# A change to a kernel

A Trainium2 kernel in Tile for eight cores. Each change is traced through the code before it is run; then its result is given, and at the end why.

## The inputs

From the reference program:

~~~python
D_MODEL = 2048
BATCH = 1
SEQ = 256
DEPTH = 1
GRID_W = 64
CTX_LEN = 256
SSM_HEADS = 32
SSM_HEAD_DIM = 64
D_SSM = SSM_HEADS * SSM_HEAD_DIM
SSM_GROUPS = 8
D_STATE = 128
CONV_W = 5
CHUNK = 128
D_CONV_CH = D_SSM + 2 * SSM_GROUPS * D_STATE
ATTN_HEADS = 16
KV_HEADS = 4
HEAD_DIM = 128
D_ATTN = ATTN_HEADS * HEAD_DIM
D_KV = KV_HEADS * HEAD_DIM
ROPE_THETA = 10000.0
Q_BLOCK = 128
D_FF = -(-(8 * D_MODEL) // (3 * 256)) * 256
N_MOD = 6
EPS = 1e-6
PROJ_SIZES = (D_SSM, D_CONV_CH, 2 * SSM_HEADS, D_ATTN, D_KV, D_KV, 2 * D_MODEL)
D_IN = sum(PROJ_SIZES)
kernel_name = 'hybrid_ssd_gqa_prefix_dit_block'
_drawn_inputs = setup_float32
def setup_float32(seed: int = 0) -> dict:
    key = jax.random.key(0)
    ks = jax.random.split(key, 24)
    f32 = jnp.float32
    def nrm(k, shape, fan_in, gain=1.0):
        return jax.random.normal(k, shape, f32) * (gain * fan_in ** -0.5)
    dt0 = jnp.exp(jax.random.uniform(ks[9], (DEPTH, 2, SSM_HEADS), f32,
                                     minval=float(np.log(1e-3)), maxval=float(np.log(1e-1))))
    dt_bias = dt0 + jnp.log(-jnp.expm1(-dt0))
    a_log = jnp.log(jax.random.uniform(ks[10], (DEPTH, 2, SSM_HEADS), f32, minval=1.0, maxval=16.0))
    return {
        'x': jax.random.normal(ks[0], (BATCH, SEQ, D_MODEL), f32),
        'c': jax.random.normal(ks[1], (BATCH, D_MODEL), f32),
        'ctx': jax.random.normal(ks[2], (BATCH, CTX_LEN, D_MODEL), f32),
        'c_ctx': jax.random.normal(ks[3], (D_MODEL,), f32),
        'w_mod': nrm(ks[4], (DEPTH, D_MODEL, N_MOD * D_MODEL), D_MODEL, 0.5),
        'b_mod': 0.02 * jax.random.normal(ks[5], (DEPTH, N_MOD * D_MODEL), f32),
        'norm1': 1.0 + 0.05 * jax.random.normal(ks[6], (DEPTH, D_MODEL), f32),
        'w_in': nrm(ks[7], (DEPTH, D_MODEL, D_IN), D_MODEL),
        'conv_w': nrm(ks[8], (DEPTH, CONV_W, D_CONV_CH), CONV_W),
        'conv_b': 0.02 * jax.random.normal(ks[11], (DEPTH, D_CONV_CH), f32),
        'dt_bias': dt_bias,
        'a_log': a_log,
        'd_skip': 1.0 + 0.1 * jax.random.normal(ks[12], (DEPTH, SSM_HEADS), f32),
        'ssm_norm': 1.0 + 0.05 * jax.random.normal(ks[13], (DEPTH, D_SSM), f32),
        'q_norm': 1.0 + 0.05 * jax.random.normal(ks[14], (DEPTH, HEAD_DIM), f32),
        'k_norm': 1.0 + 0.05 * jax.random.normal(ks[15], (DEPTH, HEAD_DIM), f32),
        'w_ssm_br': nrm(ks[16], (DEPTH, D_SSM, D_MODEL), D_SSM),
        'w_attn_br': nrm(ks[17], (DEPTH, D_ATTN, D_MODEL), D_ATTN),
        'w_o': nrm(ks[18], (DEPTH, D_MODEL, D_MODEL), D_MODEL),
        'norm2': 1.0 + 0.05 * jax.random.normal(ks[19], (DEPTH, D_MODEL), f32),
        'w_ffn_in': nrm(ks[20], (DEPTH, D_MODEL, 2 * D_FF), D_MODEL),
        'w_ffn_out': nrm(ks[21], (DEPTH, D_FF, D_MODEL), D_FF),
    }
def setup_float32(seed=0):
    import zlib
    import numpy as np
    out = dict(_drawn_inputs(seed))
    spreads = {}
    factors = {'ctx': 3.717,
     'norm1': 4.533,
     'conv_b': 8.0,
     'd_skip': 8.0,
     'ssm_norm': 6.292,
     'q_norm': 8.0,
     'k_norm': 8.0,
     'norm2': 3.816}
    for name, (base, spread) in spreads.items():
        noise = np.random.default_rng([zlib.crc32(name.encode()), seed]).standard_normal(out[name].shape)
        drawn = base * np.exp(spread * noise) if base else spread * noise
        out[name] = __import__('jax').numpy.asarray(drawn.astype(out[name].dtype))
    for name, factor in factors.items():
        out[name] = (out[name] * factor).astype(out[name].dtype)
    return out
def setup_inputs():
    return {k: jnp.asarray(v).astype(jnp.bfloat16) for k, v in setup_float32(0).items()}
~~~

## The kernel

This version passes the check below. Parts that the changes do not touch are left out, as marked.

~~~python
import contextlib
import ml_dtypes
import numpy as np
import concourse.bass as bass
from concourse import mybir
F32 = mybir.dt.float32
BF = mybir.dt.bfloat16
F16 = mybir.dt.float16
I32 = mybir.dt.int32
AF = mybir.ActivationFunctionType
ALU = mybir.AluOpType
C8 = ("core_a", "core_b", "hbm")
GROUPS = [list(range(8))]
EPS = 1e-6
KB = 1024
# ... lines 16 to 40 left out
def kernel(tc, ins, outs):
    nc = tc.nc
    out = outs[0]
    V, S, G, T, Q = nc.vector, nc.scalar, nc.gpsimd, nc.tensor, nc.sync
# ... lines 45 to 48 left out
    pidv = nc.vector.partition_id()
# ... lines 50 to 67 left out
    with tc.sbuf_pool(name="w", bufs=1) as wp, tc.sbuf_pool(name="act", bufs=1) as ap, \
            tc.sbuf_pool(name="tmp", bufs=2) as tp, tc.psum_pool(name="pmm", bufs=4) as pm, \
            tc.psum_pool(name="ptr", bufs=2) as pt, tc.psum_pool(name="psm", bufs=2) as ps:
        def mm():
            return pm.tile([128, 512], F32, tag="mm", name="mmt")
        negh = ap.tile([128, 5], F32, name="negh")
        V.memset(negh[:, 0:4], -0.5)
        V.memset(negh[:, 4:5], -1.0)
        def rsq(o, i, n):
            w = o.shape[-1]
            V.tensor_scalar(o, i, n * EPS, None, op0=ALU.add)
            G.tensor_tensor(o, o, negh[:, 0:w], op=ALU.pow)
        def rsqv(o, i, n, sc):
            nt = tp.tile([128, 4], F32, tag="nt", name="nt")
            x, y, t = nt[:, 0:1], nt[:, 1:2], nt[:, 2:3]
            V.tensor_scalar(x, i, n * EPS, None, op0=ALU.add)
            V.tensor_scalar(y.bitcast(I32), x.bitcast(I32), 1, None, op0=ALU.logical_shift_right)
            V.tensor_scalar(y.bitcast(I32), y.bitcast(I32), -1.0, float(0x5F3759DF), op0=ALU.mult, op1=ALU.add)
            V.tensor_scalar(x, x, -0.5, None, op0=ALU.mult)
            for it_ in range(3):
                V.scalar_tensor_tensor(t, y, x, y, op0=ALU.mult, op1=ALU.mult)
                V.scalar_tensor_tensor(y if it_ < 2 else o, t, 1.5, y, op0=ALU.add, op1=ALU.mult)
            if sc != 1.0:
                V.tensor_scalar(o, o, sc, None, op0=ALU.mult)
        def sig2(o, num, th):
            V.scalar_tensor_tensor(o, th, 1.0, num, op0=ALU.add, op1=ALU.mult)
        def sm():
            return ps.tile([128, 512], F32, tag="sm", name="smt")
        sent = []
        SYNC = mybir.DependencyInfo(mybir.DependencyClass.Sync, mybir.DependencyReason.DATA)
        ET = mybir.EngineType
        def after(ins_, on):
            tc.add_manual_dep(ins_.ins, on.ins.name, SYNC, reason="pace")
        def ld(dst, src, depth=2, on=None):
            ins_ = Q.dma_start(out=dst, in_=src)
            if depth and len(sent) >= depth:
                after(ins_, sent[-depth])
            if on is not None:
                after(ins_, on)
            sent.append(ins_)
        trib = ap.tile([128, 6, 128], BF, name="trib")
        sva = wp.tile([128, 128], BF, offset=129 * KB + 512, name="sva")
        svb = wp.tile([128, 128], BF, offset=129 * KB + 768, name="svb")
        svc = wp.tile([64, 128], BF, offset=130 * KB, name="svc")
        svd = wp.tile([4, 128], BF, offset=136 * KB + 256, name="svd")
        svn = wp.tile([14, 128], BF, offset=136 * KB, name="svn")
        xc = ap.tile([128, 4, 256], BF, name="xc")
        S.dma_start(out=xc[:, 2:4, :], in_=ins["x"][0, :, :].rearrange("(t p) n -> p t n", p=128))
        S.dma_start(out=sva[0:16, :], in_=ins["c"][0, :].rearrange("(k p) -> k p", p=128))
        S.dma_start(out=sva[16:32, :], in_=ins["c_ctx"][:].rearrange("(k p) -> k p", p=128))
        S.dma_start(out=xc[:, 0:2, :], in_=ins["ctx"][0, :, :].rearrange("(t p) n -> p t n", p=128))
        S.dma_start(out=trib[:, 5, :], in_=tri_d[:, 1, :])
        S.dma_start(out=svn[0:2, :], in_=ins["norm1"][0, :].rearrange("(j p) -> j p", p=128))
        rope = ap.tile([128, 2, 128], F32, name="rope")
        dtb = ap.tile([128, 8], BF, name="dtb")
        alg = ap.tile([128, 8], BF, name="alg")
        dsk = ap.tile([128, 4], BF, name="dsk")
        qkn = ap.tile([128, 2, 128], BF, name="qkn")
        wm1 = wp.tile([128, 16, 2, 256], BF, offset=76 * KB, name="wm1")
        wmod = ins["w_mod"][0, :, :].rearrange("(k p) (i n) -> p k i n", p=128, i=6)
        win = ins["w_in"][0, :, :].rearrange("(k p) n -> p k n", p=128)
        def load_cols(dst, c0, pidexpr, n, nsplit=1, on=None, depth=4):
            st = 16 // nsplit
            for kk in range(nsplit):
# ... lines 132 to 138 stand in the diff
        with tc.manual_schedule(engines={ET.SP}):
            for kh in range(4):
                if kh == 2:
                    for j in range(2):
                        Q.dma_start(out=svn[2 + 6 * j:8 + 6 * j, :], in_=bmr[:, bass.ds(pid * 256 + 128 * j, 128)])
                for i in range(2):
                    ld(wm1[:, kh * 4:kh * 4 + 4, i, :], wmod[:, kh * 4:kh * 4 + 4, i, bass.ds(pid * 256, 256)], depth=4)
            load_cols(wx[:, :, 0:256], 2048, pid * 256, 256, 2, depth=4)
            Q.dma_start(out=svb[:], in_=ins["conv_w"][0, 0:4, :].rearrange("w (k p) -> (w k) p", p=128))
            Q.dma_start(out=svc[0:32, :], in_=ins["conv_w"][0, 4, :].rearrange("(k p) -> k p", p=128))
            Q.dma_start(out=svc[32:64, :], in_=ins["conv_b"][0, :].rearrange("(k p) -> k p", p=128))
        idb = trib[:, 5, :]
        tri = ap.tile([128, 4, 128], F32, name="tri")
        idf = tri[:, 3, :]
        onesf = tri[:, 2, :]
        oneb = ap.tile([128, 128], BF, name="oneb")
        anegt = ap.tile([128, 8], F32, name="anegt")
        qks = ap.tile([128, 2, 128], F32, name="qks")
        ssq = ap.tile([128, 4], F32, name="ssq")
        ssg = ap.tile([128, 8, 4], F32, name="ssg")
        rx = ap.tile([128, 4], F32, name="rx")
        rdh = wp.tile([128, 4, 2, 128], BF, offset=125 * KB + 512, name="rdh")
        junk = wp.tile([128, 256], F32, offset=124 * KB + 512, name="junk")
        svx = wp.tile([128, 130], F32, offset=130 * KB + 256, name="svx")
        svy = ap.tile([128, 196], F32, name="svy")
        ssmn = ap.tile([128, 2], F32, name="ssmn")
        cvw = ap.tile([128, 6, 4], F32, name="cvw")
        bmodt = ap.tile([128, 6, 2], F32, name="bmodt")
        bmod = bmodt[:].rearrange("p i j -> p (i j)")
        norm2 = svy[:, 192:194]
        cs = ap.tile([128, 16, 4], BF, name="cs")
        cf = ap.tile([128, 16, 2], F32, name="cf")
        ce = ap.tile([128, 2, 32], F32, name="ce")
        mb = ap.tile([128, 2, 2, 2], F32, name="mb")
        hS = wp.tile([128, 2, 2, 256], BF, offset=127 * KB + 512, name="hS")
        hTj = [wp.tile([128, 8, 256], BF, offset=(108 + 4 * j) * KB + 128, name=f"hTx{j}") for j in range(2)]
        hTc = wp.tile([128, 8, 512], BF, offset=116 * KB + 128, name="hTc")
        xT = ap.tile([128, 2, 2, 128], BF, name="xT")
        manual = contextlib.ExitStack()
        manual.enter_context(tc.manual_schedule(engines={ET.DVE, ET.PE, ET.Activation, ET.SP}))
        if True:
            for i in (2, 3, 0, 1):
                V.scalar_tensor_tensor(junk[:], xc[:, i, :], 1.0, xc[:, i, :], op0=ALU.mult, op1=ALU.mult, accum_out=ssq[:, i:i + 1])
            ccf = Gathers([ssg[:], hTj[0][:], hTj[1][:], hTc[:]])
            ccf.allgather(ssg[:], ssq[:])
            svp = pt.tile([128, 1024], BF, tag="tr", name="svp")
            T.transpose(svp[:, 0:32], sva[0:32, :], idb[0:32, 0:32])
            V.tensor_copy(svx[:, 0:32], svp[:, 0:32])
            S.activation(ce[:, 0, :], svx[:, 0:32], AF.Tanh, scale=0.5)
            V.tensor_scalar(ce[:, 1, :], svx[:, 0:32], 0.5, None, op0=ALU.mult)
            sig2(cf[:].rearrange("p k t -> p t k"), ce[:, 1, :].rearrange("p (t k) -> p t k", t=2), ce[:, 0, :].rearrange("p (t k) -> p t k", t=2))
            V.tensor_copy(cs[:, :, 0:2], cf[:])
            V.tensor_tensor(cs[:, :, 2:4], cf[:], cs[:, :, 0:2], op=ALU.subtract)
            norm1 = svx[:, 32:34]
            V.reduce_sum(rx[:], ssg[:].rearrange("p r f -> p f r"), axis=mybir.AxisListType.X)
            V.tensor_scalar(rx[:], rx[:], 1.0 / 2048, EPS, op0=ALU.mult, op1=ALU.add)
            G.tensor_tensor(rx[:], rx[:], negh[:, 0:4], op=ALU.pow)
            mp1 = sm()
            trj = [mm(), mm()]
            def mod1(kh):
                for i in range(2):
# ... lines 200 to 222 left out
            warm = sm()
            for n in range(22):
                T.matmul(warm[:, 0:128], idb, idb, start=True, stop=True)
            V.tensor_copy(svx[:, 32:46], svp[:, 32:46])
            V.tensor_copy(bmodt[:], svx[:, 34:46].rearrange("p (j i) -> p i j", j=2))
            V.tensor_reduce(mb[:].rearrange("p i j t -> p (i j) t"), mp1[:, 0:64].rearrange("p (h g v t) -> p g t h v", h=4, g=4, v=2), op=ALU.add, axis=mybir.AxisListType.XY)
            V.tensor_tensor(mb[:], mb[:], bmod[:, 0:4].rearrange("p (i j) -> p i j", i=2).unsqueeze(3).to_broadcast([128, 2, 2, 2]), op=ALU.add)
            for j in range(2):
                V.tensor_scalar(mb[:, 1, j, :], mb[:, 1, j, :], 1.0, norm1[:, j:j + 1], op0=ALU.add, op1=ALU.mult)
            for n in range(2):
                lo = 256 - 256 * n
                S.activation(hS[:, n, 0, :], trj[0][:, lo:lo + 256], AF.Identity, scale=mb[:, 1, 0, n:n + 1], bias=mb[:, 0, 0, n:n + 1])
                hdone = V.tensor_scalar(hS[:, n, 1, :], trj[1][:, lo:lo + 256], mb[:, 1, 1, n:n + 1], mb[:, 0, 1, n:n + 1], op0=ALU.mult, op1=ALU.add)
                if n == 0:
                    for j in range(2):
                        ccf.send(hTj[j][:], hS[:, 0, j, :])
                else:
                    ccf.send(hTc[:], hS[:, 1, :, :].rearrange("p j t -> p (j t)"))
            ccf.wait()
            ccf.close()
            S.copy(xT[:].rearrange("p a b c -> p (a b c)"), xTp[:, 0:512])
            svq = pt.tile([128, 1024], BF, tag="tr", name="svq")
            T.transpose(svq[:, 0:128], svb[:], idb)
            T.transpose(svq[:, 128:192], svc[:], idb[0:64, 0:64])
            V.tensor_copy(svy[:, 0:192], svq[:, 0:192])
            cvs = svy[:, 0:192].rearrange("p (w k) -> p w k", k=32)
            V.tensor_scalar(cvw[:, :, 0:2], cvs[:, :, bass.ds(pidv * 2, 2)], 0.5, None, op0=ALU.mult)
            V.tensor_scalar(cvw[:, :, 2:4], cvs[:, :, 16:32].rearrange("p w (g k) -> p w g k", g=2)[:, :, :, bass.ds(pidv, 1)].rearrange("p w g k -> p w (g k)"), 0.5, None, op0=ALU.mult)
        def hk(k, lo, n):
            if lo < 256:
                return hTc[:, k // 2, (k % 2) * 256 + lo:(k % 2) * 256 + lo + n]
            return hTj[k % 2][:, k // 2, lo - 256:lo - 256 + n]
        load_cols(wx[:, :, 256:384], 4096, pid * 128, 128, on=hdone)
        load_cols(wx[:, :, 384:512], 5120, pid * 128, 128)
        Q.dma_start(out=trib[:, 0, :], in_=tri_d[:, 0, :])
        Q.dma_start(out=dtb[:], in_=ins["dt_bias"][0, :, :].flatten().partition_broadcast(128))
        Q.dma_start(out=alg[:], in_=ins["a_log"][0, :, :].flatten().partition_broadcast(128))
        ld(wdt[:], win[:, :, 6144:6208], depth=2)
        load_cols(wz[:, :, :], 0, pid * 256, 256, 2)
        load_cols(wqkv[:, :, 256:384], 8256, pid * 512 - (pid // 2) * 896, 128)
        ld(rope[:], rope_d[:], depth=4)
        Q.dma_start(out=qkn[:, 0, :], in_=ins["q_norm"][0, :].partition_broadcast(128))
        Q.dma_start(out=qkn[:, 1, :], in_=ins["k_norm"][0, :].partition_broadcast(128))
        wg = wp.tile([128, 16, 512], BF, offset=76 * KB, name="wg")
        load_cols(wg[:, :, 0:256], 9280, pid * 256, 256, 2)
        Q.dma_start(out=dsk[:], in_=ins["d_skip"][0, :].partition_broadcast(128))
        Q.dma_start(out=svd[0:2, :], in_=ins["norm2"][0, :].rearrange("(j p) -> j p", p=128))
        Q.dma_start(out=svd[2:4, :], in_=ins["ssm_norm"][0, :].rearrange("(j p) -> j p", p=128))
        load_cols(wqkv[:, :, 0:256], 6208, pid * 256, 256, 2)
        load_cols(wg[:, :, 256:512], 11328, pid * 256, 256, 2)
        wsab = wp.tile([128, 2, 16, 256], BF, offset=92 * KB + 128, name="wsab")
        wsb, wab = wsab[:, 0, :, :], wsab[:, 1, :, :]
        def ld_br(parts, on=None):
            for pt_ in parts:
                nm, w, kh = ("w_ssm_br", "w_attn_br")[pt_ // 2], (wsb, wab)[pt_ // 2], pt_ % 2
                ld(w[:, kh * 8:kh * 8 + 8, :], ins[nm][0, kh * 1024:kh * 1024 + 1024, :].rearrange("(k p) n -> p k n", p=128), depth=4, on=on)
        def ld_mod2():
            for i in range(4):
                for kh in range(2):
                    ld(wm2[i][:, kh * 8:kh * 8 + 8, :], wmod[:, kh * 8:kh * 8 + 8, 2 + i, bass.ds(pid * 256, 256)], depth=4)
        G.memset(trib[:, 4, :], 1.0)
        G.tensor_tensor(trib[:, 2, :], trib[:, 4, :], trib[:, 0, :], op=ALU.subtract)
# ... lines 285 to 291 stand in the diff
        avh = ap.tile([128, 2, 4, 8], BF, name="avh")
        dec = ap.tile([128, 80], F32, name="dec")
        dtw = ap.tile([128, 4, 8], F32, name="dtw")
        xtk = ap.tile([128, 4, 256], BF, name="xtk")
        btk = ap.tile([128, 4, 128], BF, name="btk")
        xk = ap.tile([128, 2, 256], BF, name="xk")
        zs = ap.tile([128, 2, 256], BF, name="zs")
        hst = ap.tile([128, 4, 256], BF, name="hst")
        M = ap.tile([128, 4, 512], BF, tag="Mx", bufs=1, name="M")
        vt = ap.tile([128, 4, 128], BF, name="vt")
        qT = ap.tile([128, 2, 4, 128], BF, name="qT")
        kT = ap.tile([128, 2, 512], BF, name="kT")
        yT = ap.tile([128, 2, 2, 128], BF, name="yT")
        oT = ap.tile([128, 512], BF, name="oT")
        mx = ap.tile([128, 4], F32, name="mx")
        sme = ap.tile([128, 4], F32, name="sme")
        sg = ap.tile([128, 4, 256], F32, name="sg")
        m2 = ap.tile([128, 4, 2], F32, name="m2")
        gt1h = ap.tile([128, 2], F32, name="gt1h")
        a2 = ap.tile([128, 2], F32, name="a2")
        gdg = tp.tile([128, 2, 128], F32, tag="t1k", bufs=3, name="gdg")
        ysa = ap.tile([128, 4], F32, name="ysa")
        xas = [ap.tile([128, 2, 129], BF, name=f"xa{i}") for i in range(2)]
        ssG = [ap.tile([8, 128], F32, name=f"ssG{i}") for i in range(2)]
        t = {}
        def hb4(a):
            return a.unsqueeze(2).to_broadcast([128, 4, 64])
        def x4(a):
            return a.rearrange("p (h q) -> p h q", h=4)
        def xs_mm(ch, t0, ks=range(16)):
            if (ch, t0) not in t:
                t[ch, t0] = mm()
            for k in ks:
                T.matmul(t[ch, t0][:, 0:256], wx[:, k, ch * 128:(ch + 1) * 128], hk(k, t0, 256), start=(k == 0), stop=(k == 15))
        def conv(ch, t0):
            def cw(w):
                return cvw[:, w, ch:ch + 1]
            u = t[ch, t0][:, 0:256]
            acc = tp.tile([128, 256], F32, tag="cv", bufs=4, name="acc")
            us = wp.tile([128, 256], F32, offset=(129 + (ch * 2 + t0 // 256) % 3) * KB + 512, name=f"us{ch}{t0}")
            S.activation(acc[:], u, AF.Identity, scale=cw(2), bias=cvw[:, 5, ch:ch + 1])
            S.copy(us[:], u)
            for w in (0, 1, 3, 4):
                d = w - 2
                o0, o1 = max(0, -d), 256 - max(0, d)
                V.scalar_tensor_tensor(acc[:, o0:o1], us[:, o0 + d:o1 + d], cw(w), acc[:, o0:o1], op0=ALU.mult, op1=ALU.add)
            t["conv"] = (ch, t0, acc)
        def conv2(c):
            ch, t0, acc = c
# ... lines 341 to 353 stand in the diff
            S.activation(dta[:], dta[:], AF.Ln, bias=1.0)
        def softplus2():
            V.scalar_tensor_tensor(dt[:], dt[:], 0.0, dta[:], op0=ALU.max, op1=ALU.add)
            V.tensor_tensor(av[:], dt[:], anegt[:].unsqueeze(1).to_broadcast([128, 4, 8]), op=ALU.mult)
            V.tensor_copy(avh[:, 0, :, :], av[:])
            V.tensor_tensor(avh[:, 1, :, :], av[:], avh[:, 0, :, :], op=ALU.subtract)
        def decay_mm():
            dcp = t["dc"] = sm()
            def cols(o, n):
                return dcp[:, o:o + n * 8].rearrange("p (i c) -> p i c", c=8)
            for o, m, ts, cs_ in ((cols(0, 4)[:, :, 0:4], 2, slice(0, 4), slice(0, 4)), (cols(0, 4)[:, :, 4:8], 3, slice(0, 4), slice(4, 8)),
                                  (cols(32, 2)[:, :, 0:4], 0, slice(2, 4), slice(0, 4)), (cols(32, 2)[:, :, 4:8], 1, slice(2, 4), slice(4, 8)),
                                  (cols(48, 4), 4, slice(0, 4), slice(0, 8))):
                for v in range(2):
                    T.matmul(o, trib[:, m, :], avh[:, v, ts, cs_], start=(v == 0), stop=(v == 1))
        def decay_post():
            S.activation(dec[:], t["dc"][:, 0:80], AF.Exp)
            V.tensor_tensor(dtw[:], dec[:, 0:32].rearrange("p (i c) -> p i c", i=4), dt[:], op=ALU.mult)
            V.tensor_tensor(dtw[:, 0, 0:4], dtw[:, 0, 0:4], dec[:, 56:60], op=ALU.mult)
            V.tensor_tensor(dtw[:, 1, 4:8], dtw[:, 1, 4:8], dec[:, 52:56], op=ALU.mult)
        def xb_tr():
            xtp = pt.tile([128, 1024], BF, tag="tr", name="xtp")
            for i in (2, 3, 0, 1):
                for j in range(2):
                    T.transpose(xtp[:, (i * 2 + j) * 128:(i * 2 + j + 1) * 128], fm[:, j, i * 128:(i + 1) * 128], idb)
            V.tensor_copy(xtk[:].rearrange("p a b -> p (a b)"), xtp[:])
            btp = pt.tile([128, 1024], BF, tag="tr", name="btp")
            for i in range(4):
                T.transpose(btp[:, i * 128:(i + 1) * 128], fm[:, 2, i * 128:(i + 1) * 128], idb)
            S.copy(btk[:].rearrange("p a b -> p (a b)"), btp[:, 0:512])
        def xw_pool(part):
            if part == 0:
                t["xw"] = wp.tile([128, 6, 256], BF, offset=132 * KB + 512, name="xw")
            xw = t["xw"]
            for n in range(part * 3, part * 3 + 3):
                i, d = ((0, 0), (1, 0), (0, 1), (1, 1), (2, 0), (3, 1))[n]
                (V if part else G).tensor_tensor(x4(xw[:, n, :]), x4(xtk[:, i, :]), hb4(dtw[:, i, d * 4:d * 4 + 4]), op=ALU.mult)
        def xk_pool(its):
            for it in its:
                G.tensor_tensor(x4(xk[:, it, :]), x4(xtk[:, 2 + it, :]), hb4(dsk[:]), op=ALU.mult)
        def xd_dve():
            xd = t["xd"] = wp.tile([128, 4, 256], BF, offset=136 * KB + 512, name="xd")
            for it in range(2):
                for d in range(2):
                    V.tensor_tensor(x4(xd[:, it * 2 + d, :]), x4(xtk[:, 2 + it, :]), hb4(dt[:, 2 + it, d * 4:d * 4 + 4]), op=ALU.mult)
        def g_mm():
            gp = t["gp"] = sm()
            Gm = t["Gm"] = wp.tile([128, 4, 128], BF, offset=138 * KB + 512, name="Gm")
            for it in range(2):
                T.matmul(gp[:, it * 128:(it + 1) * 128], fm[:, 2, 256 + it * 128:384 + it * 128], fm[:, 3, 256 + it * 128:384 + it * 128], start=True, stop=True)
        def g_post():
            gp, Gm = t["gp"], t["Gm"]
            for it in range(2):
                for d in range(2):
                    V.tensor_tensor(Gm[:, it * 2 + d, :], gp[:, it * 128:(it + 1) * 128], tri[:, d, :], op=ALU.mult)
        def seg_rh(n):
            it, d = n // 2, n % 2
            for v in range(2):
                rh = t["rh", n, v] = tp.tile([128, 4, 128], BF, tag=f"rh{v}", bufs=2, name="rh")
                if n == 2 and v == 0:
                    for h in range(4):
                        S.activation(rh[:, h, :], trib[:, d, :], AF.Copy, scale=av[:, 2 + it, d * 4 + h:d * 4 + h + 1])
                    continue
                (G if v and n != 3 else V).tensor_tensor(rh[:], trib[:, d, :].unsqueeze(1).to_broadcast([128, 4, 128]),
                                              avh[:, v, 2 + it, d * 4:d * 4 + 4].unsqueeze(2).to_broadcast([128, 4, 128]), op=ALU.mult)
        def seg(n):
            ep = mm()
            for v in range(2):
                T.matmul(ep[:], trib[:, 2 + n % 2, :], t["rh", n, v][:].rearrange("p a b -> p (a b)"), start=(v == 0), stop=(v == 1))
            E = t["E", n] = tp.tile([128, 512], BF, tag="E", name="E")
            S.activation(E[:], ep[:], AF.Exp)
        def seg2(n):
            V.tensor_tensor(M[:, n, :].rearrange("p (h t) -> p h t", h=4), t["E", n][:].rearrange("p (h t) -> p h t", h=4),
                            t["Gm"][:, n, :].unsqueeze(1).to_broadcast([128, 4, 128]), op=ALU.mult)
        def z_mm():
            t["z"] = mm()
            for it in range(2):
                for k in range(16):
                    T.matmul(t["z"][:, it * 256:(it + 1) * 256], hk(k, 256 + it * 128, 128), wz[:, k, :], start=(k == 0), stop=(k == 15))
        def z_post():
            ze = tp.tile([128, 512], F32, tag="t2k", bufs=2, name="ze")
            S.activation(ze[:], t["z"][:], AF.Tanh, scale=0.5)
            sig2(zs[:].rearrange("p a b -> p (a b)"), t["z"][:], ze[:])
        qkb = wp.tile([128, 2, 2, 3, 128], BF, offset=124 * KB + 512, name="qkb")
# ... lines 438 to 460 stand in the diff
            cck.allgather(kvG[:], kvs[:])
            cck.close()
            ld_br((1, 2, 3), ks_)
            ld_mod2()
        rtab = wp.tile([128, 2, 2, 3, 128], F32, offset=8 * KB, name="rtab")
        kl = wp.tile([128, 512], F16, offset=14 * KB, name="kl")
        def rope_tab():
            V.tensor_copy(qks[:, 0, :], qkn[:, 0, :])
            V.tensor_scalar(qks[:, 1, :], qkn[:, 1, :], 128 ** 0.5, None, op0=ALU.mult)
            def af(a, f):
                return a.rearrange("p (a f c) -> p a f c", a=2, f=2)[:, :, f, :]
            for it in range(2):
                cs64 = rope[:, it, :].rearrange("p (v a c) -> p v a c", v=2, a=2)
                for h, wv in ((0, qks[:, 0, :]), (2, qks[:, 1, :])):
                    for f in range(2):
                        V.tensor_tensor(af(rtab[:, 0, it, h, :], f), cs64[:, 0], af(wv, f), op=ALU.mult)
                        V.scalar_tensor_tensor(af(rtab[:, 1, it, h, :], f), cs64[:, 1], 1.0 if f else -1.0, af(wv, 1 - f), op0=ALU.mult, op1=ALU.mult)
            S.copy(rtab[:, :, :, 1, :], rtab[:, :, :, 0, :])
        def k_copy():
            V.tensor_copy(kl[:].unsqueeze(1), t["kvG"][:, bass.ds((pidv // 2) * 2, 1), :])
        def v_copy():
            V.tensor_copy(vt[:].rearrange("p i d -> p (i d)").unsqueeze(1), t["kvG"][:, bass.ds((pidv // 2) * 2 + 1, 1), :].bitcast(BF))
        def q_mm(i, ks=range(16)):
            if ("pq", i) not in t:
                t["pq", i] = mm()
            pq = t["pq", i]
            for k in ks:
                T.matmul(pq[:, 0:256], hk(k, i * 128, 128), wqkv[:, k, 0:256], start=(k == 0), stop=(k == 15))
        def q_sq(i):
            pq = t["pq", i]
            sq3 = tp.tile([128, 2], F32, tag="sq3", name="sq3")
            rq = t["rq", i] = tp.tile([128, 2], F32, tag="rq", name="rq")
            jk = wp.tile([128, 128], BF, offset=127 * KB + 512, name=f"jk{i}")
            for h in range(2):
                S.activation(jk[:], pq[:, h * 128:(h + 1) * 128], AF.Square, accum_out=sq3[:, h:h + 1])
            G.tensor_scalar(rq[:], sq3[:], 128 * EPS, None, op0=ALU.add)
            G.tensor_tensor(rq[:], rq[:], negh[:, 0:2], op=ALU.pow)
        def kc_post(i):
            kf = t["kf", i] = tp.tile([128, 128], F32, tag="ssr", name="kf")
            V.tensor_tensor(kf[:], kl[:, i * 128:(i + 1) * 128], qks[:, 1, :], op=ALU.mult)
            S.copy(kcb[:, 0, i, :], kf[:])
        def kc_post_b(i):
            G.tensor_tensor(kcb[:, 1, i, :], t["kf", i][:], kcb[:, 0, i, :], op=ALU.subtract)
        def q_scale(i):
            tq = t["tq", i] = tp.tile([128, 3, 128], F32, tag="t15", bufs=3, name="tq")
            S.copy(tq[:, 2, :], kl[:, i * 128:(i + 1) * 128])
            for h in range(2):
                S.activation(tq[:, h, :], t["pq", i][:, h * 128:(h + 1) * 128], AF.Copy, scale=t["rq", i][:, h:h + 1])
        def qk_post_a(i):
            tq, it = t["tq", i], i - 2
            t1 = t["t1", i] = wp.tile([128, 3, 128], F32, offset=(129 + i - 2) * KB + 512 * (i - 1), name=f"t1{i}")
            t2 = t["t2", i] = tp.tile([128, 3, 128], F32, tag="t15", bufs=3, name="t2")
            V.tensor_tensor(t1[:], tq[:], rtab[:, 0, it, :, :], op=ALU.mult)
            def half(a, x):
                return a.rearrange("p h (a f c) -> p h a f c", a=2, f=2)[:, :, :, x, :]
            for hf in range(2):
                for a in range(2):
                    G.tensor_tensor(half(t2[:], hf)[:, :, a, :], half(tq[:], 1 - hf)[:, :, a, :], half(rtab[:, 1, it, :, :], hf)[:, :, a, :], op=ALU.mult)
        def qk_post_b(i):
            t1, t2, it = t["t1", i], t["t2", i], i - 2
            V.tensor_tensor(t1[:], t1[:], t2[:], op=ALU.add)
            S.copy(qkb[:, 0, it, :, :], t1[:])
# ... lines 523 to 525 left out
        def qk_tr(v):
# ... lines 527 to 535 left out
            (S.copy if v == 0 else V.tensor_copy)(kT[:, v, :], qkp[:, 0:512])
            (S.copy if v == 0 else V.tensor_copy)(qT[:, v, :, :].rearrange("p a b -> p (a b)"), qkp[:, 512:1024])
        def state_mm():
            xw = t["xw"]
            h0p = t["h0"] = mm()
# ... lines 541 to 543 left out
            sxp = t["sx"] = mm()
            T.matmul(sxp[:, 0:256], btk[:, 2, :], xw[:, 4, :], start=True, stop=True)
            T.matmul(sxp[:, 256:512], btk[:, 3, :], xw[:, 5, :], start=True, stop=True)
        def state_post():
# ... lines 548 to 551 left out
            S.copy(hst[:, 0:2, :].rearrange("p a b -> p (a b)"), h0p[:])
        def state_post2():
            htm, sxp = t["htm"], t["sx"]
            V.tensor_tensor(hst[:, 2, :], htm[:, 0, :], sxp[:, 256:512], op=ALU.add)
            V.tensor_tensor(hst[:, 3, :], htm[:, 1, :], sxp[:, 0:256], op=ALU.add)
        def y_mm(it):
            xd = t["xd"]
            yp = t["yp", it] = mm()
# ... lines 560 to 564 left out
            yo = t["yo", it] = mm()
# ... lines 566 to 573 left out
        def y_post_b(it):
            ya, yp = t["ya", it], t["yp", it]
            V.tensor_tensor(ya[:, 0, :], ya[:, 0, :], ya[:, 1, :], op=ALU.add)
            V.tensor_tensor(ya[:, 0, :], ya[:, 0, :], yp[:, 0:256], op=ALU.add)
            (V if it else G).tensor_tensor(ya[:, 0, :], ya[:, 0, :], zs[:, it, :], op=ALU.mult)
        def y_sq(it):
            ya = t["ya", it]
            S.activation(ya[:, 1, :], ya[:, 0, :], AF.Square, accum_out=ysa[:, it:it + 1])
# ... lines 582 to 609 left out
        def score(g):
# ... lines 611 to 613 left out
            sp = mm()
# ... lines 615 to 617 left out
            S.activation(P[:, g, :], sp[:], AF.Exp, bias=mx[:, g:g + 1], accum_out=sme[:, g:g + 1])
# ... lines 619 to 626 left out
        def pt_mm(g):
            P, PT, dg = t["PP"][:, 0:4, :], t["PP"][:, 4:8, :], t["dg"]
            pp = mm()
            for kt in range(4):
                T.matmul(pp[:, kt * 128:(kt + 1) * 128], P[:, g, kt * 128:(kt + 1) * 128], dg[:, g, :], start=True, stop=True)
            (S.copy if g % 2 else V.tensor_copy)(PT[:, :, g * 128:(g + 1) * 128], pp[:].rearrange("p (k q) -> p k q", k=4))
        def pv():
            PT = t["PP"][:, 4:8, :]
            ao = mm()
            for kt in range(4):
                T.matmul(ao[:], vt[:, kt, :], PT[:, kt, :], start=(kt == 0), stop=(kt == 3))
            t["oTc"] = S.copy(oT[:], ao[:])
            t["cc"].allgather(t["oG"][:], oT[:])
        def keep_warm(n):
            w_ = sm()
            for _ in range(n):
                T.matmul(w_[:, 0:128], idb, idb, start=True, stop=True)
        def gate(n, ks=range(16)):
            if ("gq", n) not in t:
                t["gq", n] = mm() if n < 2 else sm()
            gq = t["gq", n]
            for k in ks:
                T.matmul(gq[:, 0:256], wg[:, k, n * 128:(n + 1) * 128], hk(k, 256, 256), start=(k == 0), stop=(k == 15))
        def gate_post(n):
            S.activation(sg[:, n, :], t["gq", n][:, 0:256], AF.Tanh, scale=0.5)
        def mod2_steps():
            t["mp2"] = sm()
            for i in (0, 1, 2, 3):
                for j in range(2):
                    o = i * 2 + j
                    for k in range(16):
                        T.matmul(t["mp2"][:, o * 2:o * 2 + 2], wm2[i][:, k, j * 128:(j + 1) * 128], cs[:, k, 0:4:2], start=(k == 0), stop=(k == 15))
                        yield
        m2s = mod2_steps()
        def mods(n):
            for _ in range(n):
                next(m2s, None)
        def mod2_post():
            mp2 = t["mp2"]
            m2f = m2[:].rearrange("p a b -> p (a b)")
            V.tensor_tensor(m2f, mp2[:, 0:16:2], bmod[:, 4:12], op=ALU.add)
            V.tensor_tensor(m2f, mp2[:, 1:16:2], m2f, op=ALU.add)
            V.tensor_scalar(gt1h[:], m2[:, 0, :], 0.5, None, op0=ALU.mult)
            V.scalar_tensor_tensor(a2[:], m2[:, 2, :], 1.0, norm2, op0=ALU.add, op1=ALU.mult)
            for th in range(2):
                V.tensor_copy(xas[th][:, :, 128:129].rearrange("p j t -> p (j t)"), m2[:, 1, :])
            for j in range(2):
                V.tensor_scalar(gdg[:, j, :], idf, m2[:, 3, j:j + 1], 0.5, op0=ALU.mult, op1=ALU.mult)
        def gt2_bcast():
            gt2b = t["gt2b"] = wp.tile([128, 256], F32, offset=130 * KB + 512, name="gt2b")
            gbp = sm()
            T.matmul(gbp[:, 0:256], onesf, gdg[:].rearrange("p j n -> p (j n)"), start=True, stop=True)
            S.copy(gt2b[:], gbp[:, 0:256])
        wfi = ins["w_ffn_in"][0, :, :].rearrange("(k p) n -> p k n", p=128)
        wfo = ins["w_ffn_out"][0, :, :].rearrange("(r f) n -> r f n", r=8)
        pieces = []
        def open_ffn():
            t["wf"] = wp.tile([128, 16, 1408], BF, offset=0, name="wf")
            t["wo"] = wp.tile([128, 16, 256], BF, offset=76 * KB, name="wo")
            def cut(c0, c1, u, d0, nk):
                for k in range(0, 16, nk):
                    yield t["wf"][:, k:k + nk, d0:d0 + c1 - c0], wfi[:, k:k + nk, bass.ds(pid * 704 + (u * 5632 + c0), c1 - c0)]
            a = [*cut(0, 384, 0, 0, 4), *cut(0, 384, 1, 768, 4)]
            o = [(t["wo"][:, kh * 8:kh * 8 + 8, :], ins["w_o"][0, kh * 1024:kh * 1024 + 1024, :].rearrange("(k p) n -> p k n", p=128)) for kh in range(2)]
            pieces.extend([*a[:3], *o, *a[3:], *cut(384, 704, 0, 384, 4), *cut(384, 640, 1, 1152, 8), *cut(640, 704, 1, 704, 16)])
        def feed(n, on=None, depth=2):
            for _ in range(n):
                ld(*pieces.pop(0), on=on, depth=depth)
        def load_w1():
            for r in range(8):
                ld(w1[:, r, :, :], wfo[r, 0:640, :].rearrange("(i p) n -> p i n", p=128), depth=3)
            for v in range(2):
                ld(w2[v * 64:v * 64 + 64, :, :], wfo[:, 640:704, :].rearrange("(q v) p n -> v p q n", v=2)[v], depth=3)
        if True:
            ld_br((0,))
            ev, od = range(0, 16, 2), range(1, 16, 2)
            xs_mm(0, 256, ev)
            xs_mm(1, 256, ev)
            xs_mm(0, 256, od)
            conv(0, 256)
            xs_mm(1, 256, od)
            segs = [(1, 256), (0, 0), (1, 0), (2, 256), (2, 0), (3, 256)]
            for n, (ch, t0) in enumerate(segs):
                if n:
                    xs_mm(ch, t0)
                c0 = t["conv"]
# ... lines 713 to 732 stand in the diff
            xk_pool((0,))
            gate(1)
            mpool = tc.manual_schedule(engines={ET.Pool})
            mpool.__enter__()
            seg_rh(0)
            seg_rh(1)
            z_post()
            q_mm(2, range(8))
            g_mm()
            decay_mm()
            q_mm(2, range(8, 16))
            decay_post()
            g_post()
            gate_post(0)
            q_sq(2)
            gate_post(1)
            svr = pt.tile([128, 1024], BF, tag="tr", name="svr")
            T.transpose(svr[:, 0:4], svd[:], idb[0:4, 0:4])
            V.tensor_copy(svy[:, 192:196], svr[:, 0:4])
            V.tensor_scalar(ssmn[:], svy[:, 194:196], 16.0, None, op0=ALU.mult)
            seg(0)
            seg(1)
            q_mm(3)
            seg_rh(2)
            xw_pool(0)
            k_copy()
            seg_rh(3)
            xw_pool(1)
            v_copy()
            q_scale(2)
            q_sq(3)
            kc_post(0)
            kc_post(1)
            qk_post_a(2)
            seg2(0)
            seg2(1)
            q_scale(3)
            seg(2)
            seg(3)
            gate(2, range(8))
            state_mm()
            xd_dve()
            state_post()
            gate(2, range(8, 16))
            gate_post(2)
            qk_post_a(3)
            xk_pool((1,))
            state_post2()
            seg2(2)
            seg2(3)
            y_mm(0)
            gate(3, range(8))
            qk_post_b(2)
            qk_post_b(3)
            y_post(0)
            kc_post_b(0)
            kc_post_b(1)
            qk_post_c(2)
            qk_post_c(3)
            y_mm(1)
            gate(3, range(8, 12))
# ... lines 794 to 843 left out
        def branch(th, n):
            w = wsb if n < 2 else wab
            j = n % 2
            if ("bp", th) not in t:
                t["bp", th] = mm()
# ... lines 849 to 853 left out
        def merge(th):
# ... lines 855 to 857 left out
            done = V.tensor_tensor(mb2[:], mt[:, 0:2, :], mt[:, 2:4, :], op=ALU.add)
            t["cc"].allgather(mGa[:, th, :, :], mb2[:].rearrange("p j t -> p (j t)"))
            feed(1, done, 3)
        def wo_mm(th, js=(0, 1)):
            if ("op", th) not in t:
                t["op", th] = mm()
# ... lines 864 to 866 left out
        def mid_post(th):
            xm, xa = xms[th], xas[th]
            sqb = t["sqb", th] = tp.tile([128, 2, 128], BF, tag="t5", bufs=4, name="sqb")
            for j in range(2):
                V.scalar_tensor_tensor(xm[:, j, :], t["op", th][:, j * 128:(j + 1) * 128], gt1h[:, j:j + 1], xT[:, j, th, :], op0=ALU.mult, op1=ALU.add)
# ... lines 872 to 875 left out
            S.activation(sqb[:], xm, AF.Square)
        def sums(th):
            sqb = t["sqb", th]
            sp2 = sm()
# ... lines 880 to 888 left out
        def xm_tr(th):
            xkp = sm()
            for j in range(2):
                T.transpose(xkp[:, j * 128:(j + 1) * 128], xms[th][:, j, :], idf)
            S.copy(xmk[th][:], xkp[:, 0:256])
        def norm(th):
            rp = sm()
# ... lines 896 to 904 left out
        def norm2b(th):
            rp = sm()
            T.matmul(rp[:, 0:128], onesf, t["rdg", th][:], start=True, stop=True)
            V.tensor_copy(rbs[th][:], rp[:, 0:128])
        def ffn_mm(th, i, us=(0, 1)):
            if ("fp", th, i) not in t:
                t["fp", th, i] = mm()
# ... lines 912 to 917 left out
        def post_a(th, i):
# ... lines 919 to 923 left out
            V.tensor_tensor(tgu[:, 0:n, :], fv[:, 0:n, 0:128], rb[:].unsqueeze(1).to_broadcast([128, n, 128]), op=ALU.mult)
# ... lines 925 to 932 left out
        def post_b(th, i):
            hid, bs, tgu, sl = hids[th], t["bs", th, i], t["tgu", th, i], t["sl", th, i]
            pe = 128 if i < 5 else 64
            V.scalar_tensor_tensor(tgu[0:pe, 0, :], tgu[0:pe, 0, :], bs[0:pe, 0:1], tgu[0:pe, 1, :], op0=ALU.add, op1=ALU.mult)
# ... lines 937 to 944 left out
        def out_g1(th, lo, hi, rs):
            if ("fo", th, lo) not in t:
                t["fo", th, lo] = mm()
# ... lines 948 to 950 left out
        def out_g2(th, lo, hi, fG):
# ... lines 952 to 957 left out
            V.tensor_tensor(fb[:, lo:hi], ft[:, lo:hi], xmk[th][:, lo:hi], op=ALU.add)
# ... lines 959 to 1040 left out
~~~

## The check

Each version is built for the chip and then run in the instruction-level simulator with its race detector on. The run must end, and the outputs must be finite and agree with the reference within bounds. A version can fail by a data race, a semaphore race, a deadlock, NaN or inf, wrong values, a read of memory that it has not written, or a refusal by the build. The simulator fills memory that was never written with NaN and refuses most reads of bytes that still belong to an earlier tile. Tile gives a tile its slot at its first write; tiles of one tag take their slots in the order in which the code first writes them, while other ready work may be reordered; a deadlock over slots is found when the kernel is built.

## Change 1, to the kernel above

~~~diff
--- before.py
+++ after.py
@@ -132,7 +132,7 @@
                 ld(dst[:, kk * st:(kk + 1) * st, :], win[:, kk * st:(kk + 1) * st, bass.ds(pidexpr + c0, n)], on=on, depth=depth)
         wx = wp.tile([128, 16, 512], BF, offset=0, name="wx")
         wdt = wp.tile([128, 16, 64], BF, offset=16 * KB, name="wdt")
-        wqkv = wp.tile([128, 16, 384], BF, offset=18 * KB, name="wqkv")
+        wqkv = wp.tile([128, 16, 392], BF, offset=18 * KB, name="wqkv")
         wz = wp.tile([128, 16, 256], BF, offset=34 * KB, name="wz")
         wm2 = [wp.tile([128, 16, 256], BF, offset=(44 + 8 * i) * KB, name=f"wm2{i}") for i in range(4)]
         bmr = ins["b_mod"][0, :].rearrange("(i n) -> i n", i=6)
@@ -285,7 +285,6 @@
         G.tensor_tensor(trib[:, 1, :], trib[:, 2, :], idb, op=ALU.add)
         G.tensor_tensor(trib[:, 3, :], trib[:, 0, :], idb, op=ALU.subtract)
         fm = ap.tile([128, 4, 512], BF, name="fm")
-        wds = ap.tile([128, 16, 2, 4], BF, name="wds")
         dt = ap.tile([128, 4, 8], F32, name="dt")
         dta = ap.tile([128, 4, 8], F32, name="dta")
         av = ap.tile([128, 4, 8], F32, name="av")
@@ -341,13 +340,9 @@
             ex = tp.tile([128, 256], F32, tag="cv", bufs=4, name="ex")
             S.activation(ex[:], acc[:], AF.Tanh)
             sig2(fm[:, ch, t0:t0 + 256], acc[:], ex[:])
-        def dt_mm():
-            t["dt"] = sm()
-            for i in range(4):
-                for k in range(16):
-                    T.matmul(t["dt"][:, i * 8:i * 8 + 8], hk(k, i * 128, 128), wds[:, k, :, :].rearrange("p d h -> p (d h)"), start=(k == 0), stop=(k == 15))
         def softplus():
-            V.tensor_tensor(dt[:], t["dt"][:, 0:32].rearrange("p (i c) -> p i c", i=4), dtb[:].unsqueeze(1).to_broadcast([128, 4, 8]), op=ALU.add)
+            for g_ in (1, 0):
+                V.tensor_tensor(dt[:, 2 * g_:2 * g_ + 2, :], kvt(g_)[:, :, 128:136], dtb[:].unsqueeze(1).to_broadcast([128, 2, 8]), op=ALU.add)
             V.tensor_scalar(dta[:], dt[:], -1.0, None, op0=ALU.mult)
             V.tensor_tensor(dta[:], dta[:], dt[:], op=ALU.min)
             S.activation(dta[:], dta[:], AF.Exp)
@@ -438,23 +433,27 @@
         kcb = wp.tile([128, 2, 2, 128], BF, offset=128 * KB + 512, name="kcb")
         kvc = wp.tile([128, 2, 512], F16, offset=30 * KB, name="kvc")
         kvs = wp.tile([128, 512], F16, offset=32 * KB, name="kvs")
+        def kvt(g_):
+            return t["kv", g_][:, 0:272].rearrange("p (i d) -> p i d", i=2)
         def kv_mm():
-            t["kv"] = mm()
-            for i in (2, 3, 0, 1):
-                for k in range(16):
-                    T.matmul(t["kv"][:, i * 128:(i + 1) * 128], hk(k, i * 128, 128), wqkv[:, k, 256:384], start=(k == 0), stop=(k == 15))
+            for g_ in (1, 0):
+                t["kv", g_] = mm()
+                for i in range(2):
+                    for k in range(16):
+                        T.matmul(kvt(g_)[:, i, :], hk(k, (2 * g_ + i) * 128, 128), wqkv[:, k, 256:392], start=(k == 0), stop=(k == 15))
         def kv_sq():
-            kv = t["kv"]
             rk = t["rk"] = tp.tile([128, 8], F32, tag="rk", bufs=1, name="rk")
             jk = wp.tile([128, 128], BF, offset=127 * KB + 512, name="jkv")
-            for i in range(4):
-                S.activation(jk[:], kv[:, i * 128:(i + 1) * 128], AF.Square, accum_out=rk[:, i:i + 1])
-            S.copy(kvc[:, 1, :].bitcast(BF), kv[:])
+            for i in (2, 3, 0, 1):
+                S.activation(jk[:], kvt(i // 2)[:, i % 2, 0:128], AF.Square, accum_out=rk[:, i:i + 1])
+            for g_ in (1, 0):
+                S.copy(kvc[:, 1, g_ * 256:(g_ + 1) * 256].bitcast(BF).rearrange("p (i d) -> p i d", i=2), kvt(g_)[:, :, 0:128])
             G.tensor_scalar(rk[:, 4:8], rk[:, 0:4], 128 * EPS, None, op0=ALU.add)
             G.tensor_tensor(rk[:, 4:8], rk[:, 4:8], negh[:, 0:4], op=ALU.pow)
         def kv_send():
-            V.tensor_tensor(kvc[:, 0, :].rearrange("p (i d) -> p i d", i=4), t["kv"][:].rearrange("p (i d) -> p i d", i=4),
-                            t["rk"][:, 4:8].unsqueeze(2).to_broadcast([128, 4, 128]), op=ALU.mult)
+            for g_ in (1, 0):
+                V.tensor_tensor(kvc[:, 0, g_ * 256:(g_ + 1) * 256].rearrange("p (i d) -> p i d", i=2), kvt(g_)[:, :, 0:128],
+                                t["rk"][:, 4 + 2 * g_:6 + 2 * g_].unsqueeze(2).to_broadcast([128, 2, 128]), op=ALU.mult)
             ks_ = V.tensor_copy(kvs[:].unsqueeze(1), kvc[:, bass.ds(pidv % 2, 1), :])
             kvG = t["kvG"] = wp.tile([128, 8, 512], F16, offset=0, name="kvG")
             cck = Gathers([kvG[:]])
@@ -713,20 +712,19 @@
                 conv(ch, t0)
                 conv2(c0)
                 if n == 2:
-                    V.tensor_copy(wds[:], wdt[:].rearrange("p k (d h) -> p k d h", d=2)[:, :, :, bass.ds(pidv * 4, 4)])
+                    V.tensor_copy(wqkv[:, :, 384:392].rearrange("p k (d h) -> p k d h", d=2), wdt[:].rearrange("p k (d h) -> p k d h", d=2)[:, :, :, bass.ds(pidv * 4, 4)])
             z_mm()
             conv2(t["conv"])
-            dt_mm()
             V.memset(oneb[:], 1.0)
             for n in (0, 4):
                 V.tensor_copy(tri[:, n // 2:n // 2 + 2, :], trib[:, n:n + 2, :])
             S.activation(anegt[:], alg[:], AF.Exp)
             V.tensor_scalar(anegt[:], anegt[:], -1.0, None, op0=ALU.mult)
-            softplus()
             kv_mm()
             gate(0)
             rope_tab()
             kv_sq()
+            softplus()
             kv_send()
             xb_tr()
             softplus2()
~~~

### Trace

1. Hunks in order.
 - `wqkv` grows from `[128, 16, 384]` to `[128, 16, 392]` BF, still at `offset=18 * KB`.
 - `wds` is removed.
 - `dt_mm` and its `sm()` bank are removed. `softplus` now reads `kvt(g_)[:, :, 128:136]` for `g_` 1 and 0.
 - `kvt` is new. `kv_mm` takes two `mm` banks instead of one and streams columns 256:392.
 - `kv_sq` and `kv_send` read the two banks.
 - The dt columns are copied into `wqkv[:, :, 384:392]` at `n == 2`. `softplus()` moves behind `kv_sq()`.

2. Do the 272 columns fit a bank, and are the groups separate? 2 x 136 fp32 is 1088 bytes of 2048. For `g_ = 1`, `i = 0` writes columns 0:136 over k = 0..15, then `i = 1` writes 136:272 over k = 0..15. The second `start=True` clears the bank's bits, but by then the first group is complete and its data remain, as the Trainium skill's PSUM page says only bits are cleared. `g_ = 0` has its own tile. Token blocks are `(2 * g_ + i) * 128`: 256, 384, then 0, 128. These match `hk` (`hTj` for lo >= 256, `hTc` below).

3. Are the new columns in the right order and written before use? The `wdt` view `p k d h`, with `bass.ds(pidv * 4, 4)`, gives k, d, h. The destination `(d h)` is 8 columns, d major, as `wds` was. `load_cols` fills 256:384 and 0:256 by DMA, and the copy fills 384:392, so all 392 have a writer before `kv_mm`. The copy at `n == 2` is traced before `kv_mm`, so Tile orders the matmul behind it.

4. Are the new reads of the PSUM tiles legal? `softplus` adds one PSUM operand and one SBUF operand into fp32 SBUF. `kv_sq` reads columns 0:128 of each half for tokens i = 2, 3, 0, 1 into `rk[:, i:i + 1]`. `kv_send` uses `rk[:, 4 + 2 * g_:6 + 2 * g_]`: 6:8 for `g_ = 1`, 4:6 for `g_ = 0`, which agrees. The `bitcast(BF)` slice is 256 two-byte elements split `(i d)`, i = 2. Shapes agree. `kvt` is defined later in the text than `softplus` but before its call.

5. Do four `mm` slots suffice? First writes run z, kv1, kv0, gq0, gq1, pq2. At `gate(1)` four are held: z, kv1, kv0, gq0. The kv banks are read last by `kv_send`, z by `z_post`. Neither needs `gate(1)`'s result: the Vector stream before `kv_send` needs `kv_mm`, and `xb_tr`'s transposes precede `gate(1)` on TensorE. pq2 then needs one more slot, which z or a kv bank gives back. The `mm` tag by itself raises no cycle, provided `kv_send` can run. The `sm` tag has one fewer user.

6. Is there room for the wider `wqkv`? Bytes per partition: 16 x 392 x 2 = 12544. It starts at 18 x 1024 = 18432 and ends at 30976. Before, 16 x 384 x 2 = 12288 ended at 30720 = 30 KB exactly. `kvc = wp.tile([128, 2, 512], F16, offset=30 * KB, name="kvc")` spans 30720 to 32768. The two tiles now share 30720 to 30976, 256 bytes. `kvs` at 32 KB and `wz` at 34 KB remain clear.

7. Which data lie in the shared bytes? Row k = 15 starts at 18432 + 15 x 784 = 30192, so the shared part is columns 264 to 391 of k = 15. `q_mm` reads columns 0:256, ending at 30704, below the overlap. Those values are therefore not overwritten for `q_mm`. The last readers of the shared columns are `kv_mm`'s k = 15 matmuls. By bytes alone the overwrite would be harmless.

8. But are the tiles' lifetimes compatible? `kvc` takes its place at its first write, the `S.copy(kvc[:, 1, ...])` in `kv_sq`. That place includes bytes of `wqkv`, so it must wait for the release of `wqkv`, and the language gives each tile one release that depends on all its accessors. The accessors of `wqkv` include `q_mm(2, range(8))`, `q_mm(2, range(8, 16))` and `q_mm(3)`, all written after `kv_sq`.

9. Can those matmuls run while `kv_sq`'s copy waits? TensorE is under `manual_schedule`, entered before and with no exit in the printed lines, as are DVE and Activation; the order is the code's. On TensorE: `kv_mm`, `gate(0)`, `xb_tr`, `gate(1)`, `q_mm(2, range(8))`, `g_mm`, `decay_mm`, `q_mm(2, range(8, 16))`, `seg(0)`, `seg(1)`, `q_mm(3)`.
 - `decay_mm` reads `avh`, written in `softplus2`.
 - `softplus2` needs `dta`, whose `S.activation(dta[:], dta[:], AF.Exp)` and `AF.Ln` in `softplus` now stand behind the `kvc` copy on Activation.
 - Activation is held by that copy.

 So `q_mm(3)` waits on `decay_mm`, that on `avh`, that on Activation, that on the `kvc` slot, and that on `q_mm(3)`. The cycle is closed.

10. Would the cycle vanish if only the bytes at 30720:30976 counted, not the tile's first write? `kvc[:, 0, 0:256]`, written by `kv_send` with `g_ = 0`, covers 30720 to 31232 and hits the overlap. That instruction is on DVE before `softplus2`, so `avh` still waits, and with it `decay_mm` and `q_mm(3)`. The cycle remains as long as `wqkv` counts as live until its last reader.

11. Do other tiles have the same trouble? `kvG` at 0 to 8 KB and `rtab` at 8 to 14 KB lie over `wx`, whose last printed use is `xs_mm` before `kv_mm`. `kl` at 14 KB likewise. None meet `wqkv`, so these close. The removal of `wds` frees 256 bytes in `act`, with no wait going with it.

12. Weighing. Arithmetic, shapes, PSUM groups and column order hold. The one fault is the 256-byte overlap of `wqkv` with `kvc`, with later reads of `wqkv` standing behind the `kvc` writes in fixed engine orders. Such a wait over a slot is met when the kernel is built. A lesser chance is that overlap by offset is treated as stale tile data, or, if only bytes really read count, that it passes. The forecast is a deadlock at build.

Verdict before the run: it deadlocks (chance of passing: 8 in 100).

### Result

The version deadlocked.

~~~text
concourse.bass_interp.DeadlockException: Deadlock detected!
Tile kvc_411 (needed by I-759, InstTensorCopy from kernel.py::450) is waiting for a slot of tag 'offset=30720 bytes=2048 bufs=1 align_bytes=32' of pool 'w' (bufs=1); live tiles on the bytes of that tag's free slots: wqkv_140.
Tile mmt_809 (needed by I-810, InstMatmult from kernel.py::648) is waiting for a slot of tag 'mm' of pool 'pmm' (bufs=4); all of that tag's slots are held by mmt_610, mmt_651, mmt_684, mmt_717.
If the tiles on a line above must be live at the same time, raise bufs= for their tag or give some of them another tag.
If tiles on the same bytes must be live at the same time, give one of them other bytes, for example with offset= or a larger ring window.
Core 0, ins I-760, InstTensorCopy from kernel.py::450 deadlocked waiting for instruction I-759, InstTensorCopy from kernel.py::450 to start in instruction I-760
Core 0, ins I-763, InstTensorTensor from kernel.py::345 deadlocked waiting for instruction I-759, InstTensorCopy from kernel.py::450 to complete in instruction I-763
Core 0, ins I-764, InstTensorTensor from kernel.py::345 deadlocked waiting for instruction I-760, InstTensorCopy from kernel.py::450 to complete in instruction I-764
Core 0, ins I-764, InstTensorTensor from kernel.py::345 deadlocked waiting for instruction I-763, InstTensorTensor from kernel.py::345 to start in instruction I-764
Core 0, ins I-765, InstTensorScalarPtr from kernel.py::346 deadlocked waiting for instruction I-764, InstTensorTensor from kernel.py::345 to complete in instruction I-765
Core 0, ins I-765, InstTensorScalarPtr from kernel.py::346 deadlocked waiting for instruction I-763, InstTensorTensor from kernel.py::345 to complete in instruction I-765
Core 0, ins I-766, InstTensorTensor from kernel.py::347 deadlocked waiting for instruction I-763, InstTensorTensor from kernel.py::345 to complete in instruction I-766
[cut]
~~~

## Trying a fix

Steps 6, 8 and 9 found this: `kvc_411`, needed by I-759 (line 450), waits on live `wqkv_140`; `mmt_809` for `gate(1)` waits behind it. The message is cut. `kvc` must start at 30976 or later; `kvs` moves too, using the printed gap below `wz`.

~~~diff
--- before.py
+++ after.py
@@ -432,6 +432,6 @@
         qkb = wp.tile([128, 2, 2, 3, 128], BF, offset=124 * KB + 512, name="qkb")
         kcb = wp.tile([128, 2, 2, 128], BF, offset=128 * KB + 512, name="kcb")
-        kvc = wp.tile([128, 2, 512], F16, offset=30 * KB, name="kvc")
-        kvs = wp.tile([128, 512], F16, offset=32 * KB, name="kvs")
+        kvc = wp.tile([128, 2, 512], F16, offset=30 * KB + 256, name="kvc")
+        kvs = wp.tile([128, 512], F16, offset=32 * KB + 256, name="kvs")
         def kvt(g_):
             return t["kv", g_][:, 0:272].rearrange("p (i d) -> p i d", i=2)
~~~

`wqkv` ends at 30976, where `kvc` now begins; `kvc` ends at 33024 and `kvs` at 34048, below `wz` at 34816. The copies need no release of `wqkv`, so the kv banks drain and `gate(1)` gets a slot. A left-out tile in the 256 newly used bytes, or a value or race fault hidden by the deadlock, remains the risk. Both look unlikely from the printed lines. Chance of passing: 88 in 100.

The patched version passed the check.

The run confirms that the new places of `kvc` and `kvs` cure the deadlock; the patched version was not run on a chip. It gives up no part of the change. The forecast's risk of a tile in the 256 newly used bytes was a guess at left-out lines. "`kvc` must start at 30976 or later" is too strong: `wdt`'s 2048 bytes at `16 * KB` have their last printed read at `n == 2`, another place untested here.

## Why change 1 failed

A tile placed by offset claims all its bytes at its first write. If it overlaps an earlier tile, that write waits for the last use of the earlier tile, whether or not the shared bytes are themselves read again. This is how Tile orders overlapping tiles, and the message shows the same. Here the printed last use of `wqkv` is `q_mm(3)`, which stands behind `gate(1)` on TensorE. `gate(1)` waits for an `mm` slot, and the last readers of the four tiles that hold the slots stand behind the held copy. Before the change, `wqkv` ended exactly where `kvc` begins, which kept the two apart.

On a chip. The build stops while the instructions are being ordered, so no program exists and nothing reaches a chip.

The trace in hindsight. Steps 6 and 8 hold and decided it. Step 9 closes the cycle at `decay_mm`; the message shows TensorE stopping earlier, at a `gate` matmul for want of an `mm` slot. Step 5 made the clearance of the slots depend on `kv_send` running, the condition that failed. The result settles step 10's doubt: the whole of `kvc` is claimed at its first write, since the instruction held writes `kvc[:, 1, ...]`, which lies within bytes 31744 to 32768, outside the shared 256.

To carry over. When a tile placed by a fixed `offset=` grows, add up its new end in bytes against the next tile's offset. If they overlap, see whether the earlier tile's last use waits, through engine order, data or slots, for the later tile's first write.
